# A change to a kernel

A Trainium2 kernel in Tile for eight cores. Each change is traced through the code before it is run; then its result is given, and at the end why.

## The inputs

From the reference program:

~~~python
D_MODEL = 2048
BATCH = 1
SEQ = 256
DEPTH = 2
CHUNK = 64
A_HEADS = 8
A_HEAD_DIM = 128
IDX_HEADS = 16
IDX_DIM = 64
TOPK_MAX = 256
Q_BLOCK = 128
B_HEADS = 16
B_KV_HEADS = 2
B_HEAD_DIM = 64
WINDOW = 128
WIN_CHUNKS = WINDOW // CHUNK
D_FF = 4 * D_MODEL
N_BUCKETS = 32
MAX_DISTANCE = 128
EPS = 1e-6
A_WIDTH = A_HEADS * A_HEAD_DIM
B_WIDTH = B_HEADS * B_HEAD_DIM
B_KV_WIDTH = B_KV_HEADS * B_HEAD_DIM
IN_SPLITS = (A_WIDTH, A_WIDTH, A_WIDTH, IDX_HEADS * IDX_DIM, IDX_DIM, IDX_HEADS, B_WIDTH, B_KV_WIDTH, B_KV_WIDTH)
IN_WIDTH = sum(IN_SPLITS)
kernel_name = "hybrid_dsa_swa_gated_trunk"
_drawn_inputs = setup_float32
def setup_float32(seed: int = 0) -> dict:
    key = jax.random.key(0)
    ks = jax.random.split(key, 13)
    f32 = jnp.float32
    def w(k, shape, fan_in):
        return jax.random.normal(k, shape, f32) * (fan_in ** -0.5)
    return {
        "x": jax.random.normal(ks[0], (BATCH, SEQ, D_MODEL), f32),
        "w_in": w(ks[1], (DEPTH, D_MODEL, IN_WIDTH), D_MODEL),
        "w_gate": w(ks[2], (DEPTH, D_MODEL, 2 * D_MODEL), D_MODEL),
        "w_branch_a": w(ks[3], (DEPTH, A_WIDTH, D_MODEL), A_WIDTH),
        "w_branch_b": w(ks[4], (DEPTH, B_WIDTH, D_MODEL), B_WIDTH),
        "w_out": w(ks[5], (DEPTH, D_MODEL, D_MODEL), D_MODEL),
        "w_up": w(ks[6], (DEPTH, D_MODEL, D_FF), D_MODEL),
        "w_down": w(ks[7], (DEPTH, D_FF, D_MODEL), D_FF),
        "norm_mix": 1.0 + 0.02 * jax.random.normal(ks[8], (DEPTH, D_MODEL), f32),
        "norm_mlp": 1.0 + 0.02 * jax.random.normal(ks[9], (DEPTH, D_MODEL), f32),
        "sinks": 0.5 * jax.random.normal(ks[10], (DEPTH, B_HEADS), f32),
        "rel_bias": 0.1 * jax.random.normal(ks[11], (N_BUCKETS, A_HEADS + B_HEADS), f32),
        "final_norm": 1.0 + 0.02 * jax.random.normal(ks[12], (D_MODEL,), f32),
    }
def setup_float32(seed=0):
    import zlib
    import numpy as np
    out = dict(_drawn_inputs(seed))
    spreads = {}
    factors = {'sinks': 8.0, 'rel_bias': 3.303, 'final_norm': 2.921}
    for name, (base, spread) in spreads.items():
        noise = np.random.default_rng([zlib.crc32(name.encode()), seed]).standard_normal(out[name].shape)
        drawn = base * np.exp(spread * noise) if base else spread * noise
        out[name] = __import__('jax').numpy.asarray(drawn.astype(out[name].dtype))
    for name, factor in factors.items():
        out[name] = (out[name] * factor).astype(out[name].dtype)
    return out
def setup_inputs():
    return {k: jnp.asarray(v).astype(jnp.bfloat16) for k, v in setup_float32(0).items()}
~~~

## The kernel

This version passes the check below.

~~~python
import numpy as np
import concourse.bass as bass
import ml_dtypes
from concourse import mybir
BF = mybir.dt.bfloat16
F32 = mybir.dt.float32
ALU = mybir.AluOpType
ACT = mybir.ActivationFunctionType
AX = mybir.AxisListType
RG = [list(range(8))]
CORES = ("core_a", "core_b", "hbm")
NEG = -1.0e30
TAKEN = -3.0e38
EPS = 1e-6
DEPTH = 2
D = 2048
def input_shard_spec():
    return {
        "w_branch_a": (None, None, CORES),
        "w_branch_b": (None, None, CORES),
        "w_out": (None, None, CORES),
        "w_up": (None, None, CORES),
        "w_down": (None, CORES, None),
        "norm_mlp": (None, CORES),
        "sinks": (None, CORES),
        "final_norm": (CORES,),
    }
def _bucket_onehot():
    rel = np.arange(127, -256, -1)
    n = np.abs(rel)
    large = np.full_like(n, 8)
    for t in (12, 16, 23, 32, 46, 64, 91):
        large += n >= t
    bucket = np.where(n < 8, n, large) + np.where(rel > 0, 16, 0)
    return (bucket[None, :] == np.arange(32)[:, None]).astype(np.float32)
def _admissible():
    c = np.arange(256) // 64
    return np.where(c[None, :] <= c[:, None], 0.0, NEG).astype(np.float32)
STARTUP = (
    "aP1 bP1 aSC bSC aP2a BT aTA aH*6 bP2a aKB bTA xH*6 aP2b xH*2 aS1 xH*2 bP2b aTE aV bV aS1x aS2 bH*2 aS3 bH*2 aG0 bH*2 aE0 "
    "bTE aD1 bG0 aD1x aD2 aD3 bE0 bS1 aG1 bS1x bS2 aE1 bS3 bD1 bG1 bD1x bE1 bD2 bD3 aBR aBX bBR bBX aO1 aO2 bO1 bO2 "
    "aU0 aU1 aU2 aU3 bU0 bU1 bU2 bU3"
)
SECOND = (
    "aN0 aN1 aN2 aN3 bN0 bN1 aM1 bN2 aM2 bN3 aP1 aSC aKB aP2a bM1 aTA aH*4 aP2b bM2 aH*4 aS1 aV aH*4 aS1x aS2 aS3 aG0 aE0 aH*4 "
    "aTE bP1 bSC bP2a aD1 aG1 aD1x aE1 aD2 aD3 bTA bH*2 bP2b bH*4 bS1 bV bH*2 bS1x bH*2 bS2 bS3 bH*2 aBR bH*4 bTE aBX "
    "bG0 bE0 aO1 bD1 bG1 aO2 bD1x bE1 bD2 bD3 aU0 bBR bBX aU1 aU2 bO1 aU3 bO2 aN0 aN1 bU0 aN2 bU1 aN3 bU2 aM1 bU3 aM2 bN0 aM3 "
    "bN1 bN2 bN3 bM1 bM2 bM3"
)
def _tokens(text):
    for t in text.split():
        name, _, n = t.partition("*")
        for _ in range(int(n or 1)):
            if name[0] == "x":
                yield "a" + name[1:]
                yield "b" + name[1:]
            else:
                yield name
def kernel(tc, ins, outs):
    nc = tc.nc
    out = outs[0]
    pid = nc.partition_id()
    bf = ml_dtypes.bfloat16
    def coll(outs, stream):
        outs = outs if isinstance(outs, list) else [outs]
        return tc.collective(replica_groups=RG, shared_outs=outs, sems=len(outs), stream=stream)
    def send(cc, out_ap, in_ap, slot=0, **pattern):
        recv = cc.sems[slot]
        inc = cc.remote_dma_broadcast_einops(out_ap, in_ap, remote_sem=recv, **pattern)
        cc.wait_inc(recv, inc, acquire=[out_ap])
    onehot_d = nc.inline_tensor(_bucket_onehot().astype(bf), name="onehot")
    adm_d = nc.inline_tensor(_admissible(), name="adm")
    ident_d = nc.inline_tensor(np.eye(128, dtype=np.float32), name="identity")
    sel_d = nc.inline_tensor(np.tile(np.eye(16, dtype=np.float32), (8, 8)), name="selsum")
    with (
        tc.sbuf_pool(name="cst", bufs=1) as cst,
        tc.sbuf_pool(name="wts", bufs=1) as wts,
        tc.sbuf_pool(name="wk", bufs=1) as wk,
        tc.psum_pool(name="ps", bufs=1) as ps,
        tc.tile_pool(name="dr", bufs=1, space=bass.MemoryType.DRAM) as dr,
    ):
        wdmas = []
        def wload(out_ap, in_ap):
            inst = nc.sync.dma_start(out=out_ap, in_=in_ap)
            depth = 4 if len(wdmas) < 26 else 3
            if len(wdmas) >= depth:
                tc.add_manual_dep(
                    inst.ins,
                    wdmas[-depth].ins.name,
                    mybir.DependencyInfo(mybir.DependencyClass.Sync, mybir.DependencyReason.DATA),
                    reason="pace weights",
                )
            wdmas.append(inst)
        def mmtile(name):
            return ps.tile([128, 512], F32, tag="mm", bufs=4, name=name)
        def attile(name):
            return ps.tile([128, 512], F32, tag="at", bufs=2, name=name)
        def tptile(name, dt=F32):
            return ps.tile([128, 512 if dt == F32 else 1024], dt, tag="tp", bufs=2, name=name)
        xo = []
        for b in range(2):
            t = wk.tile([128, 256], BF, tag=f"xo{b}", bufs=1, name=f"xo{b}")
            nc.sync.dma_start(out=t[:], in_=ins["x"][0, 128 * b : 128 * b + 128, bass.ds(pid * 256, 256)])
            xo.append(t)
        identf = cst.tile([128, 128], F32, name="identf")
        nc.scalar.dma_start(out=identf[:], in_=ident_d[:, :])
        gsb = cst.tile([128, 8], BF, name="gsb")
        def load_gain_mix(l):
            with nc.allow_non_contiguous_dma("small gains"):
                nc.scalar.dma_start(
                    out=gsb[:, 4 * l : 4 * l + 2], in_=ins["norm_mix"][l, bass.ds(pid * 256, 256)].rearrange("(k p) -> p k", p=128)
                )
        load_gain_mix(0)
        identb = cst.tile([128, 128], BF, name="identb")
        nc.vector.tensor_copy(identb[:], identf[:])
        gs = cst.tile([128, 8], F32, name="gs")
        onesf = cst.tile([128, 128], F32, name="onesf")
        nc.vector.memset(onesf[:], 1.0)
        onesb = cst.tile([128, 128], BF, name="onesb")
        nc.vector.memset(onesb[:], 1.0)
        nhalf = cst.tile([128, 1], F32, name="nhalf")
        nc.vector.memset(nhalf[:], -0.5)
        W = [dict() for _ in range(DEPTH)]
        def krows(ap):
            return ap.rearrange("(k p) c -> p k c", p=128)
        def kload(t, src, pieces):
            n = t.shape[1] // pieces
            for i in range(pieces):
                wload(t[:, n * i : n * i + n, :], krows(src(128 * n * i, 128 * n * i + 128 * n)))
        def load_idx(l):
            w_in = ins["w_in"]
            w = W[l]
            w["ki"] = wts.tile([128, 16, 144], BF, name="wki")
            kload(w["ki"][:, :, 64:144], lambda r0, r1: w_in[l, r0:r1, 4096:4176], 2)
            w["qi"] = wts.tile([128, 16, 128], BF, name="wqi")
            kload(w["qi"], lambda r0, r1: w_in[l, r0:r1, bass.ds(pid * 128 + 3072, 128)], 4)
        def load_att(l):
            w_in = ins["w_in"]
            w = W[l]
            w["tm"] = wts.tile([128, 16, 192], BF, name="wtm")
            for nm, off in (("qa", 0), ("ka", 1024), ("qb", 4176), ("kb", 5200), ("va", 2048)):
                if nm == "kb":
                    w["kb"] = wts.tile([128, 16, 128], BF, name="wkb")
                    kload(w["kb"][:, :, 0:64], lambda r0, r1: w_in[l, r0:r1, bass.ds((pid // 4) * 64 + off, 64)], 2)
                    continue
                if nm == "va":
                    t = w["tm"][:, :, 0:128]
                else:
                    t = w[nm] = wts.tile([128, 16, 128], BF, name="w" + nm)
                kload(t, lambda r0, r1: w_in[l, r0:r1, bass.ds(pid * 128 + off, 128)], 4)
                if l == 0 and nm == "ka":
                    bias_read()
            kload(w["tm"][:, :, 128:192], lambda r0, r1: w_in[l, r0:r1, bass.ds((pid // 4) * 64 + 5328, 64)], 2)
        def load_gate(l):
            w = W[l]
            for nm, off in (("ga", 0), ("gb", 2048)):
                w[nm] = wts.tile([128, 16, 256], BF, name="w" + nm)
                kload(w[nm], lambda r0, r1: ins["w_gate"][l, r0:r1, bass.ds(pid * 256 + off, 256)], 4)
        def load_branch(l):
            w = W[l]
            for nm, key in (("a", "w_branch_a"), ("b", "w_branch_b")):
                w[nm] = wts.tile([128, 8, 256], BF, name="wbr" + nm)
                kload(w[nm], lambda r0, r1: ins[key][l, r0:r1, :], 2)
        def load_out(l):
            w = W[l]
            w["o"] = wts.tile([128, 16, 256], BF, name="wout")
            kload(w["o"], lambda r0, r1: ins["w_out"][l, r0:r1, :], 4)
        def load_up(l):
            W[l]["up"] = []
            for i in range(4):
                t = wts.tile([128, 16, 256], BF, tag="mlp", bufs=8, name=f"wup{i}")
                kload(t, lambda r0, r1: ins["w_up"][l, r0:r1, 256 * i : 256 * i + 256], 4)
                W[l]["up"].append(t)
        def load_dn(l):
            W[l]["dn"] = []
            for i in range(4):
                t = wts.tile([128, 8, 512], BF, tag="mlp", bufs=8, name=f"wdn{i}")
                kload(t, lambda r0, r1: ins["w_down"][l, r0:r1, 512 * i : 512 * i + 512], 4)
                W[l]["dn"].append(t)
        KV = []
        kv = dict(
            kiz=cst.tile([128, 2, 256], BF, name="kiz"),
            kbz=cst.tile([128, 2, 256], BF, name="kbz"),
            ka=cst.tile([128, 256], BF, name="ka"),
            va=[cst.tile([128, 128], BF, name=f"va{b}") for b in range(2)],
            vb=[cst.tile([128, 2, 64], BF, name=f"vb{b}") for b in range(2)],
            vmix=cst.tile([128, 2, 64], BF, name="vmix"),
        )
        KV = [kv, kv]
        def zero_kv(l):
            for nm in ("kiz", "kbz"):
                nc.vector.memset(KV[l][nm][64:128, 0, :], 0.0)
                nc.vector.memset(KV[l][nm][0:64, 1, :], 0.0)
        C = {}
        def consts():
            ohb = wk.tile([32, 383], BF, tag="ohb", bufs=1, name="ohb")
            nc.scalar.dma_start(out=ohb[:], in_=onehot_d[:, :])
            tab = cst.tile([32, 24], BF, name="tab")
            nc.scalar.dma_start(out=tab[:], in_=ins["rel_bias"][:, :])
            C["raw"] = (ohb, tab)
        def consts_late():
            with nc.allow_non_contiguous_dma("small gains"):
                for l in range(2):
                    if l > 0:
                        load_gain_mix(l)
                    nc.scalar.dma_start(
                        out=gsb[:, 4 * l + 2 : 4 * l + 4], in_=ins["norm_mlp"][l, :].rearrange("(k p) -> p k", p=128)
                    )
            small = wk.tile([1, 512], BF, tag="small", bufs=1, name="small")
            nc.scalar.dma_start(out=small[0:1, 0:4], in_=ins["sinks"][:, :].rearrange("(o l) h -> o (l h)", o=1))
            nc.scalar.dma_start(out=small[0:1, 256:512], in_=ins["final_norm"][:].rearrange("(o c) -> o c", o=1))
            C["selsum"] = selsum = cst.tile([128, 128], F32, name="selsum")
            nc.scalar.dma_start(out=selsum[:], in_=sel_d[:, :])
            C["adm"] = []
            for b in range(2):
                t = cst.tile([16, 256], F32, name=f"adm{b}")
                nc.scalar.dma_start(out=t[:], in_=adm_d[bass.ds(pid * 16 + 128 * b, 16), :])
                C["adm"].append(t)
            C["small"] = small
        def consts2():
            ohb, tab = C["raw"]
            tab3 = cst.tile([32, 3], BF, name="tab3")
            nc.vector.tensor_copy(tab3[:, 0:1], tab[:, bass.ds(pid, 1)])
            nc.vector.tensor_copy(tab3[:, 1:3], tab[:, bass.ds(pid * 2 + 8, 2)])
            vps = tptile("vps")
            nc.tensor.matmul(vps[0:3, 0:383], tab3[:], ohb[:], start=True, stop=True)
            vrow = wk.tile([3, 384], BF, tag="vrow", bufs=1, name="vrow")
            nc.vector.tensor_copy(vrow[:, 0:383], vps[0:3, 0:383])
            nc.vector.memset(vrow[:, 383:384], 0.0)
            C["vrow"] = vrow
        def consts3():
            small = C["small"]
            nc.vector.tensor_copy(gs[:, 2:8], gsb[:, 2:8])
            sps = tptile("sps")
            nc.tensor.matmul(sps[:, 0:4], onesb[0:1, :], small[0:1, 0:4], start=True, stop=True)
            C["sink"] = sink = cst.tile([128, 4], F32, name="sink")
            nc.scalar.copy(sink[:], sps[:, 0:4])
            fps = tptile("fps")
            nc.tensor.matmul(fps[:, 0:256], onesb[0:1, :], small[0:1, 256:512], start=True, stop=True)
            C["gfin"] = gfin = cst.tile([128, 256], F32, name="gfin")
            nc.scalar.copy(gfin[:], fps[:, 0:256])
        def bias_write():
            C["BB"] = [cst.tile([128, 2, 128], BF, name=f"BB{b}") for b in range(2)]
            C["vdr"] = vdr = dr.tile([3, 384], BF, name="vdr")
            nc.gpsimd.dma_start(out=vdr[:, :], in_=C["vrow"][:])
        def bias_read():
            vdr = C["vdr"]
            C["rev"] = []
            for i in range(3):
                base = vdr[i : i + 1, 0:1]
                rev = wk.tile([128, 256], BF, tag="rev", bufs=3, name="rev")
                nc.sync.dma_start(out=rev[:], in_=bass.AP(base.tensor, i * 384, [[1, 128], [1, 256]]))
                C["rev"].append(rev)
        def bias_tables():
            G = []
            for i in range(3):
                t = cst.tile([128, 256], BF, name=f"G{i}")
                nc.scalar.copy(t[:], C["rev"][i][:, ::-1])
                G.append(t)
            C["G"] = G
            for b in range(2):
                for h in range(2):
                    t = C["BB"][b]
                    nc.scalar.copy(t[:, h, :], G[1 + h][:, 128:256])
                    if b == 1:
                        nc.scalar.copy(t[0:64, h, 64:128], G[1 + h][0:64, 64:128])
                    else:
                        nc.scalar.activation(t[0:64, h, 64:128], G[1 + h][0:64, 64:128], ACT.Copy, scale=0.0, bias=NEG)
        xres = [cst.tile([128, 2, 128], F32, name=f"xres{b}") for b in range(2)]
        def bc_from(col, b, name):
            diag = wk.tile([128, 128], F32, tag="diag", bufs=2, name="diag")
            nc.vector.tensor_scalar(diag[:], identf[:], col[:], None, op0=ALU.mult)
            p = tptile("bcp")
            nc.tensor.matmul(p[:, 0:128], onesf[:], diag[:], start=True, stop=True)
            t = wk.tile([128, 128], F32, tag=f"{name}{b}", bufs=1, name=name)
            nc.scalar.copy(t[:], p[:, 0:128])
            return t
        def bct(t, n):
            return t[:].unsqueeze(1).to_broadcast([128, n, 128])
        def mean_eps(ss, b):
            ms = wk.tile([128, 1], F32, tag=f"ms{b}", bufs=2, name="ms")
            nc.vector.tensor_scalar(ms[:], ss[:], 1.0 / D, EPS, op0=ALU.mult, op1=ALU.add)
            return ms
        class Chain:
            pass
        def pub_tiles(b):
            return (
                wk.tile([128, 8, 256], BF, tag=f"ev{b}", bufs=3, name="xall"),
                wk.tile([128, 8, 2], BF, tag=f"sall{b}", bufs=2, name="sall"),
            )
        def pub_x(cc, slot, b, ev, gcols, update):
            xsend = wk.tile([128, 256], BF, tag=f"xsend{b}", bufs=1, name="xsend")
            for j in range(2):
                update(j)
                nc.vector.tensor_scalar(
                    xsend[:, 128 * j : 128 * j + 128], xres[b][:, j, :], gcols[:, j : j + 1], None, op0=ALU.mult
                )
            send(cc, ev[:], xsend[:], slot, repeat="R p f -> S p R f")
            sq = wk.tile([128, 2, 128], BF, tag=f"xsq{b}", bufs=1, name="xsq")
            nc.scalar.activation(sq[:], xres[b][:], ACT.Square)
            return sq
        def pub_s(cc, slot, b, sall, sq):
            sp = tptile("sqp")
            for j in range(2):
                nc.tensor.matmul(sp[:, 0:1], sq[:, j, :], onesb[:, 0:1], start=j == 0, stop=j == 1)
            ssend = wk.tile([128, 2], BF, tag=f"sqsend{b}", bufs=1, name="sqsend")
            nc.vector.tensor_copy(ssend[:, 0:1], sp[:, 0:1])
            nc.vector.tensor_tensor(out=ssend[:, 1:2], in0=sp[:, 0:1], in1=ssend[:, 0:1], op=ALU.subtract)
            send(cc, sall[:], ssend[:], slot, repeat="R p f -> S p R f")
        def first_exchange():
            tiles = [pub_tiles(b) for b in range(2)]
            with coll([t[:] for pair in tiles for t in pair], "s0") as cc:
                sqs = []
                for b in range(2):
                    tp = tptile("xrt", BF)
                    for j in range(2):
                        nc.tensor.transpose(tp[:, 128 * j : 128 * j + 128], xo[b][:, 128 * j : 128 * j + 128], identb[:])
                    sqs.append(
                        pub_x(
                            cc, 2 * b, b, tiles[b][0], gs[:, 0:2],
                            lambda j: nc.vector.tensor_copy(xres[b][:, j, :], tp[:, 128 * j : 128 * j + 128]),
                        )
                    )
                for b in range(2):
                    pub_s(cc, 2 * b + 1, b, tiles[b][1], sqs[b])
            return tiles
        def xslice(ev, kt):
            return ev[:, kt // 2, 128 * (kt % 2) : 128 * (kt % 2) + 128]
        def sumsq(sall, b):
            ss = wk.tile([128, 1], F32, tag=f"ss{b}", bufs=2, name="ss")
            nc.vector.tensor_reduce(ss[:], sall, axis=AX.XY, op=ALU.add)
            return ss
        def chain(b):
            nk = 128 * (b + 1)
            tok = slice(128 * b, 128 * b + 128)
            ev, sall = first[b]
            for l in range(DEPTH):
                last = l == DEPTH - 1
                w, kv = W[l], KV[l]
                x = ev
                def tcols(p, dst, wt):
                    for kt in range(16):
                        nc.tensor.matmul(
                            p[:, 128 * dst : 128 * dst + 128], wt[:, kt, 0:128], xslice(x, kt), start=kt == 0, stop=kt == 15
                        )
                if b == 0:
                    nc.vector.tensor_copy(w["ki"][:, :, 0:64], w["ki"][:, :, 64:128])
                ss = sumsq(sall[:], b)
                ms = mean_eps(ss, b)
                rstd = wk.tile([128, 1], F32, tag=f"rstd{b}", bufs=1, name="rstd")
                nc.gpsimd.tensor_tensor(out=rstd[:], in0=ms[:], in1=nhalf[:], op=ALU.pow)
                pA = mmtile("pA")
                tcols(pA, 0, w["ki"])
                tcols(pA, 1, w["qi"])
                qi = wk.tile([128, 128], BF, tag=f"qi{b}", bufs=1, name="qi")
                nc.scalar.copy(qi[:], pA[:, 128:256])
                rbc = bc_from(rstd, b, "rbc")
                for kt in range(16):
                    nc.tensor.matmul(
                        pA[:, 256:272], xslice(x, kt), w["ki"][:, kt, 128:144], start=kt == 0, stop=kt == 15
                    )
                for h in range(2):
                    r = slice(64 * h, 64 * h + 64)
                    nc.vector.tensor_tensor(out=kv["kiz"][r, h, tok], in0=pA[r, 0:128], in1=rbc[r, :], op=ALU.mult)
                w2 = wk.tile([128, 2], F32, tag=f"w2{b}", bufs=1, name="w2")
                nc.vector.tensor_copy(w2[:], pA[:, bass.ds(pid * 2 + 256, 2)])
                if b == 1:
                    load_after("idx", l)
                yield "P1"
                def values():
                    pT = mmtile("pT")
                    for kt in range(16):
                        nc.tensor.matmul(pT[:, 0:192], xslice(x, kt), w["tm"][:, kt, :], start=kt == 0, stop=kt == 15)
                    nc.scalar.activation(kv["va"][b][:], pT[:, 0:128], ACT.Copy, scale=rstd[:])
                    for h in range(2):
                        nc.scalar.activation(kv["vb"][b][:, h, :], pT[:, 128:192], ACT.Copy, scale=rstd[:])
                    if b == 1:
                        nc.gpsimd.tensor_copy(kv["vmix"][0:64], kv["vb"][1][0:64])
                        nc.gpsimd.tensor_copy(kv["vmix"][64:128], kv["vb"][0][64:128])
                def scores():
                    srecv = wk.tile([128, nk], F32, tag=f"srecv{b}", bufs=1, name="srecv")
                    with coll(srecv[:], f"s{b}") as cc:
                        psc = attile("psc")
                        for h in range(2):
                            nc.tensor.matmul(
                                psc[:, 256 * h : 256 * h + nk], qi[:], kv["kiz"][:, h, 0:nk], start=True, stop=True
                            )
                        s0 = wk.tile([128, nk], F32, tag="scr", bufs=5, name="s0")
                        nc.vector.tensor_scalar(s0[:], psc[:, 0:nk], 0.0, w2[:, 0:1], op0=ALU.max, op1=ALU.mult)
                        r1 = wk.tile([128, nk], F32, tag="scr", bufs=5, name="r1")
                        nc.scalar.activation(r1[:], psc[:, 256 : 256 + nk], ACT.Relu)
                        ssend = wk.tile([128, nk], F32, tag=f"ssend{b}", bufs=1, name="ssend")
                        nc.vector.scalar_tensor_tensor(ssend[:], r1[:], w2[:, 1:2], s0[:], op0=ALU.mult, op1=ALU.add)
                        send(cc, srecv[:], ssend[:], rearrange="R (S a) c -> S (R a) c")
                    return srecv
                def top_a(srecv):
                    pss = attile("pss")
                    nc.tensor.matmul(pss[:, 0:nk], C["selsum"][:], srecv[:], start=True, stop=True)
                    wkt = wk.tile([16, nk], F32, tag=f"topk{b}", bufs=1, name="topk")
                    nc.vector.tensor_tensor(out=wkt[:], in0=pss[0:16, 0:nk], in1=C["adm"][b][:, 0:nk], op=ALU.add)
                    return wkt
                def top_b(wkt):
                    mask = wk.tile([128, nk], BF, tag=f"mask{b}", bufs=1, name="mask")
                    with coll(mask[:], f"s{b}") as cc:
                        msend = wk.tile([16, nk], BF, tag=f"msend{b}", bufs=1, name="msend")
                        nc.vector.tensor_scalar(msend[:], wkt[:], -2.0e38, NEG, op0=ALU.is_gt, op1=ALU.mult)
                        send(cc, mask[:], msend[:], repeat="R a c -> S (R a) c")
                    gm = wk.tile([128, nk], BF, tag=f"gm{b}", bufs=1, name="gm")
                    return mask, gm
                def gate_part(i):
                    nm = ("ga", "gb")[i]
                    pG = mmtile("pG")
                    for j in range(2):
                        for kt in range(16):
                            nc.tensor.matmul(
                                pG[:, 128 * j : 128 * j + 128],
                                w[nm][:, kt, 128 * j : 128 * j + 128],
                                xslice(x, kt),
                                start=kt == 0,
                                stop=kt == 15,
                            )
                    return pG
                def gate_evict(i, pG):
                    zr = wk.tile([128, 2, 128], BF, tag="scr", bufs=5, name="zr")
                    nc.vector.tensor_tensor(
                        out=zr[:], in0=pG[:, 0:256].rearrange("p (k t) -> p k t", k=2), in1=bct(rbc, 2), op=ALU.mult
                    )
                    nc.scalar.activation(
                        gt[:, 256 * i : 256 * i + 256], zr[:].rearrange("p k t -> p (k t)"), ACT.Tanh, scale=0.5
                    )
                def attproj(i):
                    pB = mmtile("pB")
                    if i == 0:
                        tcols(pB, 0, w["qa"])
                        tcols(pB, 1, w["ka"])
                        nc.vector.scalar_tensor_tensor(qa[:], pB[:, 0:128], 128.0**-0.5, rbc[:], op0=ALU.mult, op1=ALU.mult)
                        nc.vector.tensor_tensor(out=kv["ka"][:, tok], in0=pB[:, 128:256], in1=rbc[:], op=ALU.mult)
                    else:
                        tcols(pB, 0, w["qb"])
                        tcols(pB, 1, w["kb"])
                        nc.vector.scalar_tensor_tensor(qb[:], pB[:, 0:128], 64.0**-0.5, rbc[:], op0=ALU.mult, op1=ALU.mult)
                        for h in range(2):
                            r = slice(64 * h, 64 * h + 64)
                            nc.vector.tensor_tensor(out=kv["kbz"][r, h, tok], in0=pB[r, 128:256], in1=rbc[r, :], op=ALU.mult)
                def swa1():
                    pl = attile("pl")
                    if b == 0:
                        for h in range(2):
                            nc.tensor.matmul(
                                pl[:, 128 * h : 128 * h + 128], qb[:], kv["kbz"][:, h, 0:128], start=True, stop=True
                            )
                    else:
                        for h in range(2):
                            c = 128 * h
                            nc.tensor.matmul(pl[0:64, c : c + 64], qb[:, 0:64], kv["kbz"][:, h, 128:192], start=True, stop=True)
                            nc.tensor.matmul(pl[0:64, c + 64 : c + 128], qb[:, 0:64], kv["kbz"][:, h, 64:128], start=True, stop=True)
                            nc.tensor.matmul(pl[64:128, c : c + 128], qb[:, 64:128], kv["kbz"][:, h, 128:256], start=True, stop=True)
                    L = wk.tile([128, 2, 128], F32, tag="scr", bufs=5, name="Lb")
                    nc.vector.tensor_tensor(
                        out=L[:], in0=pl[:, 0:256].rearrange("p (h k) -> p h k", h=2), in1=C["BB"][b][:], op=ALU.add
                    )
                    mx = wk.tile([128, 2], F32, tag=f"mx{b}", bufs=1, name="mx")
                    nc.vector.tensor_reduce(mx[:], L[:], axis=AX.X, op=ALU.max)
                    sk = C["sink"][:, 2 * l : 2 * l + 2]
                    nc.vector.tensor_tensor(out=mx[:], in0=mx[:], in1=sk, op=ALU.max)
                    nm = wk.tile([128, 2], F32, tag=f"nm{b}", bufs=1, name="nm")
                    nc.vector.tensor_scalar(nm[:], mx[:], -1.0, None, op0=ALU.mult)
                    Pb = wk.tile([128, 2, 128], BF, tag=f"Pb{b}", bufs=1, name="Pb")
                    sm = wk.tile([128, 2], F32, tag=f"sm{b}", bufs=1, name="sm")
                    for h in range(2):
                        nc.scalar.activation(
                            Pb[:, h, :], L[:, h, :], ACT.Exp, bias=nm[:, h : h + 1], accum_out=sm[:, h : h + 1]
                        )
                    ds = wk.tile([128, 2], F32, tag=f"ds{b}", bufs=1, name="ds")
                    nc.vector.tensor_tensor(out=ds[:], in0=sk, in1=mx[:], op=ALU.subtract)
                    es = wk.tile([128, 2], F32, tag=f"es{b}", bufs=1, name="es")
                    nc.scalar.activation(es[:], ds[:], ACT.Exp)
                    return Pb, sm, es
                def swa1x(Pb, sm, es):
                    nc.vector.tensor_tensor(out=sm[:], in0=sm[:], in1=es[:], op=ALU.add)
                    nc.vector.reciprocal(sm[:], sm[:])
                    for h in range(2):
                        nc.vector.tensor_scalar(Pb[:, h, :], Pb[:, h, :], sm[:, h : h + 1], None, op0=ALU.mult)
                    return Pb
                def swa2(Pb):
                    tpb = tptile("tpb", BF)
                    for h in range(2):
                        nc.tensor.transpose(tpb[:, 128 * h : 128 * h + 128], Pb[:, h, :], identb[:])
                    PT = wk.tile([128, 256], BF, tag=f"PTb{b}", bufs=1, name="PTb")
                    nc.vector.tensor_copy(PT[:], tpb[:, 0:256])
                    return PT
                def swa3(PT):
                    po = attile("pob")
                    if b == 0:
                        for h in range(2):
                            nc.tensor.matmul(
                                po[:, 128 * h : 128 * h + 128], kv["vb"][0][:].rearrange("p a d -> p (a d)"),
                                PT[:, 128 * h : 128 * h + 128], start=True, stop=True,
                            )
                    else:
                        for h in range(2):
                            for cc, v in ((0, kv["vmix"]), (1, kv["vb"][1])):
                                c = 128 * h + 64 * cc
                                nc.tensor.matmul(
                                    po[:, c : c + 64], v[:].rearrange("p a d -> p (a d)"), PT[:, c : c + 64], start=True, stop=True
                                )
                    for h in range(2):
                        r = slice(64 * h, 64 * h + 64)
                        nc.scalar.copy(osend[r, 128:256], po[r, 128 * h : 128 * h + 128])
                def dsa1(mask, gm):
                    nc.vector.tensor_tensor(out=gm[:], in0=mask[:], in1=C["G"][0][:, 256 - nk : 256], op=ALU.add)
                    pa = attile("pa")
                    nc.tensor.matmul(pa[:, 0:nk], qa[:], kv["ka"][:, 0:nk], start=True, stop=True)
                    nL = wk.tile([128, nk], F32, tag="scr", bufs=5, name="nL")
                    nmx = wk.tile([128, 1], F32, tag=f"nmx{b}", bufs=1, name="nmx")
                    nc.vector.tensor_tensor_reduce(
                        out=nL[:], in0=pa[:, 0:nk], in1=gm[:], scale=-1.0, scalar=3.0e38, op0=ALU.add, op1=ALU.min,
                        accum_out=nmx[:],
                    )
                    Pa = wk.tile([128, nk], BF, tag=f"Pa{b}", bufs=1, name="Pa")
                    sa = wk.tile([128, 1], F32, tag=f"sa{b}", bufs=1, name="sa")
                    nc.scalar.activation(Pa[:], nL[:], ACT.Exp, bias=nmx[:], scale=-1.0, accum_out=sa[:])
                    return Pa, sa
                def dsa1x(Pa, sa):
                    nc.vector.reciprocal(sa[:], sa[:])
                    nc.vector.tensor_scalar(Pa[:], Pa[:], sa[:], None, op0=ALU.mult)
                    return Pa
                def dsa2(Pa):
                    tpa = tptile("tpa", BF)
                    for j in range(b + 1):
                        nc.tensor.transpose(tpa[:, 128 * j : 128 * j + 128], Pa[:, 128 * j : 128 * j + 128], identb[:])
                    PTa = wk.tile([128, nk], BF, tag=f"PTa{b}", bufs=1, name="PTa")
                    nc.vector.tensor_copy(PTa[:], tpa[:, 0:nk])
                    return PTa
                def dsa3(PTa):
                    ev = wk.tile([128, 8, 256], BF, tag=f"ev{b}", bufs=3, name="oall")
                    with coll(ev[:, :, 0:256], f"s{b}") as cc:
                        poa = attile("poa")
                        for j in range(b + 1):
                            nc.tensor.matmul(
                                poa[:, 0:128], kv["va"][j][:], PTa[:, 128 * j : 128 * j + 128], start=j == 0, stop=j == b
                            )
                        nc.scalar.copy(osend[:, 0:128], poa[:, 0:128])
                        send(cc, ev[:, :, 0:256], osend[:], repeat="R p f -> S p R f")
                    return ev
                qa = wk.tile([128, 128], BF, tag=f"qa{b}", bufs=1, name="qa")
                qb = wk.tile([128, 128], BF, tag=f"qb{b}", bufs=1, name="qb")
                gt = wk.tile([128, 512], BF, tag=f"gt{b}", bufs=1, name="gt")
                osend = wk.tile([128, 256], BF, tag=f"osend{b}", bufs=1, name="osend")
                subs = {}
                def strand_top():
                    s = scores()
                    yield "SC"
                    t = top_a(s)
                    yield "TA"
                    for r in range(8):
                        m8 = wk.tile([16, 8], F32, tag=f"m8{b}", bufs=2, name="m8")
                        nc.vector.max(m8[:], t[:])
                        yield "H"
                        nc.vector.match_replace(t[:], m8[:], t[:], TAKEN)
                        yield "H"
                    subs["mask"] = top_b(t)
                    yield "TE"
                    pend = dsa1(*subs["mask"])
                    yield "D1"
                    Pa = dsa1x(*pend)
                    yield "D1x"
                    PTa = dsa2(Pa)
                    yield "D2"
                    subs["o"] = dsa3(PTa)
                    yield "D3"
                def strand_swa():
                    attproj(0)
                    yield "P2a"
                    attproj(1)
                    yield "P2b"
                    pend = swa1()
                    yield "S1"
                    Pb = swa1x(*pend)
                    yield "S1x"
                    PT = swa2(Pb)
                    yield "S2"
                    swa3(PT)
                    yield "S3"
                def strand_val():
                    values()
                    if b == 1:
                        load_after("att", l)
                    yield "V"
                def strand_dup():
                    if b == 0:
                        nc.scalar.copy(w["kb"][:, :, 64:128], w["kb"][:, :, 0:64])
                    yield "KB"
                def strand_gate():
                    for i in range(2):
                        pG = gate_part(i)
                        if b == 1 and i == 1:
                            load_after("gate", l)
                        yield f"G{i}"
                        gate_evict(i, pG)
                        yield f"E{i}"
                for strand in (strand_top(), strand_swa(), strand_gate(), strand_val(), strand_dup()):
                    strands[b].append(strand)
                yield "FORK"
                o = subs["o"]
                ev = wk.tile([128, 8, 256], BF, tag=f"ev{b}", bufs=3, name="mall")
                pm = mmtile("pm")
                for i, nm in ((1, "b"), (0, "a")):
                    for j in range(2):
                        for k in range(8):
                            nc.tensor.matmul(
                                pm[:, 256 * i + 128 * j : 256 * i + 128 * j + 128],
                                w[nm][:, k, 128 * j : 128 * j + 128],
                                o[:, k, 128 * i : 128 * i + 128],
                                start=k == 0,
                                stop=k == 7,
                            )
                yield "BR"
                with coll(ev[:, :, 0:256], f"s{b}") as cc:
                    ma = wk.tile([128, 256], F32, tag="scr", bufs=5, name="ma")
                    mb = wk.tile([128, 256], F32, tag="scr", bufs=5, name="mb")
                    nc.vector.scalar_tensor_tensor(mb[:], gt[:, 256:512], 1.0, pm[:, 256:512], op0=ALU.add, op1=ALU.mult)
                    nc.vector.scalar_tensor_tensor(ma[:], gt[:, 0:256], 1.0, pm[:, 0:256], op0=ALU.add, op1=ALU.mult)
                    msend = wk.tile([128, 256], BF, tag=f"mgsend{b}", bufs=1, name="mgsend")
                    nc.vector.tensor_tensor(out=msend[:], in0=ma[:], in1=mb[:], op=ALU.add)
                    send(cc, ev[:, :, 0:256], msend[:], repeat="R p f -> S p R f")
                if b == 1:
                    load_after("branch", l)
                yield "BX"
                x2, sall = pub_tiles(b)
                with coll([x2[:], sall[:]], f"s{b}") as cc:
                    px = mmtile("px")
                    for j in range(2):
                        for kt in range(16):
                            nc.tensor.matmul(
                                px[:, 128 * j : 128 * j + 128],
                                w["o"][:, kt, 128 * j : 128 * j + 128],
                                xslice(ev, kt),
                                start=kt == 0,
                                stop=kt == 15,
                            )
                    sq = pub_x(
                        cc, 0, b, x2, gs[:, 4 * l + 2 : 4 * l + 4],
                        lambda j: nc.vector.scalar_tensor_tensor(
                            xres[b][:, j, :], px[:, 128 * j : 128 * j + 128], 0.5, xres[b][:, j, :], op0=ALU.mult, op1=ALU.add
                        ),
                    )
                    if b == 1:
                        load_after("out", l)
                    yield "O1"
                    pub_s(cc, 1, b, sall, sq)
                yield "O2"
                u = wk.tile([128, 8, 128], BF, tag=f"u{b}", bufs=1, name="u")
                for i in range(4):
                    pu = mmtile("pu")
                    for cidx in range(2):
                        for kt in range(16):
                            nc.tensor.matmul(
                                pu[:, 128 * cidx : 128 * cidx + 128],
                                w["up"][i][:, kt, 128 * cidx : 128 * cidx + 128],
                                xslice(x2, kt),
                                start=kt == 0,
                                stop=kt == 15,
                            )
                    if i == 1:
                        ms = mean_eps(sumsq(sall[:], b), b)
                        r2 = wk.tile([128, 1], F32, tag=f"r2{b}", bufs=1, name="r2")
                        nc.vector.reciprocal(r2[:], ms[:])
                        if not last:
                            r2bc = bc_from(r2, b, "r2bc")
                        else:
                            tp = tptile("xtp2")
                            for j in range(2):
                                nc.tensor.transpose(tp[:, 128 * j : 128 * j + 128], xres[b][:, j, :], identf[:])
                            xtok = wk.tile([128, 256], F32, tag=f"xtok{b}", bufs=1, name="xtok")
                            nc.scalar.copy(xtok[:], tp[:, 0:256])
                    ru = wk.tile([128, 256], BF, tag="ru", bufs=2, name="ru")
                    nc.scalar.activation(ru[:], pu[:, 0:256], ACT.Relu)
                    nc.vector.tensor_tensor(
                        out=u[:, 2 * i : 2 * i + 2, :].rearrange("p c t -> p (c t)"), in0=ru[:], in1=ru[:], op=ALU.mult
                    )
                    if b == 1 and i == 3:
                        load_after("up", l)
                    yield f"U{i}"
                dsend = wk.tile([128, 2, 1024], BF, tag="dsend", bufs=1, name="dsend")
                def down(i):
                    half, base = i // 2, 4 * (i % 2)
                    pd = mmtile("pd")
                    for cidx in range(4):
                        owner = base + cidx
                        col = 256 * (owner % 2) + 128 * half
                        for k in range(8):
                            nc.tensor.matmul(
                                pd[:, 128 * cidx : 128 * cidx + 128],
                                w["dn"][owner // 2][:, k, col : col + 128],
                                u[:, k, :],
                                start=k == 0,
                                stop=k == 7,
                            )
                    nc.scalar.copy(dsend[:, half, 128 * base : 128 * base + 512], pd[:])
                ev = wk.tile([128, 2, 8, 128], BF, tag=f"ev{b}", bufs=3, name="dall")
                for i in range(4):
                    if i % 2 == 0:
                        down(i)
                    else:
                        half = i // 2
                        with coll(ev[:, half], f"{'st'[half]}{b}") as cc:
                            down(i)
                            send(cc, ev[:, half], dsend[:, half, :], rearrange="R p (S f) -> S p R f")
                    if b == 1 and i == 3:
                        load_after("dn", l)
                    yield f"N{i}"
                if not last:
                    dall = ev
                    ev, sall = pub_tiles(b)
                    with coll([ev[:], sall[:]], f"s{b}") as cc:
                        py = mmtile("py")
                        for j in range(2):
                            for r in range(8):
                                nc.tensor.matmul(
                                    py[:, 128 * j : 128 * j + 128], identb[:], dall[:, j, r, :], start=r == 0, stop=r == 7
                                )
                        def update(j):
                            t = wk.tile([128, 128], F32, tag="scr", bufs=5, name="yt")
                            nc.vector.tensor_tensor(out=t[:], in0=py[:, 128 * j : 128 * j + 128], in1=r2bc[:], op=ALU.mult)
                            nc.vector.tensor_tensor(out=xres[b][:, j, :], in0=xres[b][:, j, :], in1=t[:], op=ALU.add)
                        sq = pub_x(cc, 0, b, ev, gs[:, 4:6], update)
                        yield "M1"
                        pub_s(cc, 1, b, sall, sq)
                    yield "M2"
                    continue
                py = mmtile("py")
                for j in range(2):
                    for r in range(8):
                        nc.tensor.matmul(
                            py[:, 128 * j : 128 * j + 128], ev[:, j, r, :], identb[:],
                            start=r == 0, stop=r == 7,
                        )
                yield "M1"
                fe = wk.tile([128, 8, 258], BF, tag=f"ev{b}", bufs=3, name="fall")
                with coll(fe[:], f"s{b}") as cc:
                    xf = wk.tile([128, 256], F32, tag="scr", bufs=5, name="xf")
                    nc.vector.scalar_tensor_tensor(xf[:], py[:, 0:256], r2[:], xtok[:], op0=ALU.mult, op1=ALU.add)
                    fsend = wk.tile([128, 258], BF, tag=f"fsend", bufs=1, name="fsend")
                    sq = wk.tile([128, 256], BF, tag="scr", bufs=5, name="fsq")
                    fss = wk.tile([128, 1], F32, tag="fss", bufs=1, name="fss")
                    nc.scalar.activation(sq[:], xf[:], ACT.Square, accum_out=fss[:])
                    nc.vector.tensor_tensor(out=fsend[:, 0:256], in0=xf[:], in1=C["gfin"][:], op=ALU.mult)
                    nc.vector.tensor_copy(fsend[:, 256:257], fss[:])
                    nc.vector.tensor_tensor(out=fsend[:, 257:258], in0=fss[:], in1=fsend[:, 256:257], op=ALU.subtract)
                    send(cc, fe[:], fsend[:], repeat="R p f -> S p R f")
                yield "M2"
                ms = mean_eps(sumsq(fe[:, :, 256:258], b), b)
                rf = wk.tile([128, 1], F32, tag=f"rstd{b}", bufs=1, name="rf")
                nc.gpsimd.tensor_tensor(out=rf[:], in0=ms[:], in1=nhalf[:], op=ALU.pow)
                ot = wk.tile([128, 8, 256], BF, tag="dsend", bufs=1, name="ot")
                rows = out[0, 128 * b : 128 * b + 128, :]
                nc.vector.tensor_scalar(ot[:, 0:4], fe[:, 0:4, 0:256], rf[:], None, op0=ALU.mult)
                nc.sync.dma_start(out=rows[:, 0:1024], in_=ot[:, 0:4].rearrange("p r c -> p (r c)"))
                if b == 0:
                    nc.vector.tensor_scalar(ot[:, 4:8], fe[:, 4:8, 0:256], rf[:], None, op0=ALU.mult)
                    nc.sync.dma_start(out=rows[:, 1024:2048], in_=ot[:, 4:8].rearrange("p r c -> p (r c)"))
                else:
                    nc.vector.tensor_scalar(ot[:, 4:6], fe[:, 4:6, 0:256], rf[:], None, op0=ALU.mult)
                    nc.scalar.activation(ot[:, 6:8], fe[:, 6:8, 0:256], ACT.Copy, scale=rf[:])
                    nc.scalar.dma_start(out=rows[:, 1024:2048], in_=ot[:, 4:8].rearrange("p r c -> p (r c)"))
                yield "M3"
        def load_after(what, l):
            if l + 1 < DEPTH:
                LOADS[what](l + 1)
        LOADS = dict(idx=load_idx, att=load_att, gate=load_gate, branch=load_branch, out=load_out, up=load_up, dn=load_dn)
        strands = [[], []]
        chains = [chain(0), chain(1)]
        STRAND_OF = {}
        for i, names in enumerate(
            ("SC TA H TE D1 D1x D2 D3", "P2a P2b S1 S1x S2 S3", "G0 E0 G1 E1", "V", "KB")
        ):
            for n in names.split():
                STRAND_OF[n] = i
        def advance(token):
            b, name = "ab".index(token[0]), token[1:]
            if name in STRAND_OF:
                if not strands[b]:
                    assert next(chains[b]) == "FORK"
                g = strands[b][STRAND_OF[name]]
            else:
                if name == "BR":
                    for s in strands[b]:
                        assert next(s, None) in (None, "KB")
                    strands[b].clear()
                g = chains[b]
            got = next(g)
            assert got == name, (token, got)
        with tc.manual_schedule(
            engines={
                mybir.EngineType.PE,
                mybir.EngineType.Activation,
                mybir.EngineType.DVE,
                mybir.EngineType.Pool,
                mybir.EngineType.SP,
            }
        ):
            consts()
            nc.vector.tensor_copy(gs[:, 0:2], gsb[:, 0:2])
            first = first_exchange()
            consts2()
            consts_late()
            bias_write()
            zero_kv(0)
            load_idx(0)
            load_att(0)
            load_gate(0)
            load_branch(0)
            load_out(0)
            load_up(0)
            load_dn(0)
            for token in _tokens(STARTUP):
                if token == "BT":
                    bias_tables()
                    continue
                advance(token)
                if token == "bSC":
                    consts3()
            for token in _tokens(SECOND):
                advance(token)
~~~

## The check

Each version is built for the chip and then run in the instruction-level simulator with its race detector on. The run must end, and the outputs must be finite and agree with the reference within bounds. A version can fail by a data race, a semaphore race, a deadlock, NaN or inf, wrong values, a read of memory that it has not written, or a refusal by the build. The simulator fills memory that was never written with NaN and refuses most reads of bytes that still belong to an earlier tile. Tile gives a tile its slot at its first write; tiles of one tag take their slots in the order in which the code first writes them, while other ready work may be reordered; a deadlock over slots is found when the kernel is built.

## Change 1, to the kernel above

~~~diff
--- before.py
+++ after.py
@@ -37,15 +37,15 @@
     c = np.arange(256) // 64
     return np.where(c[None, :] <= c[:, None], 0.0, NEG).astype(np.float32)
 STARTUP = (
-    "aP1 bP1 aSC bSC aP2a BT aTA aH*6 bP2a aKB bTA xH*6 aP2b xH*2 aS1 xH*2 bP2b aTE aV bV aS1x aS2 bH*2 aS3 bH*2 aG0 bH*2 aE0 "
-    "bTE aD1 bG0 aD1x aD2 aD3 bE0 bS1 aG1 bS1x bS2 aE1 bS3 bD1 bG1 bD1x bE1 bD2 bD3 aBR aBX bBR bBX aO1 aO2 bO1 bO2 "
-    "aU0 aU1 aU2 aU3 bU0 bU1 bU2 bU3"
+    "aP1 aSC bP1 aTA bSC aH*3 aKB aH*4 aP2a BT bTA aH bH aH bH aH bH aH bH bP2a bH aH*2 bH aH bH*2 aP2b bH aH bH*2 "
+    "aH bH bP2b aS1 aTE bH*4 aS1x aD1 aV bTE bV bS1 aG0 aS2 bG0 aD1x aD2 aS3 bS1x aD3 aE0 bD1 bE0 bS2 bD1x aG1 bD2 "
+    "bS3 aE1 bD3 aBR bG1 aBX bE1 bBR bBX aO1 aO2 bO1 aU0 bO2 aU1 aU2 bU0 aU3 bU1 bU2 bU3 aN0 aN1 aN2 aN3 bN0 bN1 "
 )
 SECOND = (
-    "aN0 aN1 aN2 aN3 bN0 bN1 aM1 bN2 aM2 bN3 aP1 aSC aKB aP2a bM1 aTA aH*4 aP2b bM2 aH*4 aS1 aV aH*4 aS1x aS2 aS3 aG0 aE0 aH*4 "
-    "aTE bP1 bSC bP2a aD1 aG1 aD1x aE1 aD2 aD3 bTA bH*2 bP2b bH*4 bS1 bV bH*2 bS1x bH*2 bS2 bS3 bH*2 aBR bH*4 bTE aBX "
-    "bG0 bE0 aO1 bD1 bG1 aO2 bD1x bE1 bD2 bD3 aU0 bBR bBX aU1 aU2 bO1 aU3 bO2 aN0 aN1 bU0 aN2 bU1 aN3 bU2 aM1 bU3 aM2 bN0 aM3 "
-    "bN1 bN2 bN3 bM1 bM2 bM3"
+    "aM1 bN2 aM2 bN3 aP1 aSC bM1 aP2a aTA aH*4 aKB bM2 aH*6 aP2b aH bP1 aS1 aH*2 bP2a bSC aH*3 bP2b aV aS1x aTE bS1 "
+    "bTA bH aG0 bH aD1 bH*2 aD1x aS2 bG0 bH aD2 aS3 bH aD3 bH*3 bV bH*2 aE0 bH*5 bTE aG1 aE1 aBR bS1x aBX bS2 bS3 "
+    "bD1 bE0 bD1x bD2 bD3 aO1 bG1 bE1 aO2 bBR bBX aU0 aU1 bO1 aU2 aU3 bO2 bU0 bU1 aN0 bU2 bU3 aN1 bN0 aN2 aN3 bN1 "
+    "bN2 bN3 aM1 aM2 bM1 bM2 aM3 bM3 "
 )
 def _tokens(text):
     for t in text.split():
@@ -682,8 +682,7 @@
                     if b == 1 and i == 3:
                         load_after("up", l)
                     yield f"U{i}"
-                dsend = wk.tile([128, 2, 1024], BF, tag="dsend", bufs=1, name="dsend")
-                def down(i):
+                def down(i, dsend):
                     half, base = i // 2, 4 * (i % 2)
                     pd = mmtile("pd")
                     for cidx in range(4):
@@ -697,16 +696,17 @@
                                 start=k == 0,
                                 stop=k == 7,
                             )
-                    nc.scalar.copy(dsend[:, half, 128 * base : 128 * base + 512], pd[:])
+                    nc.scalar.copy(dsend[:, 128 * base : 128 * base + 512], pd[:])
                 ev = wk.tile([128, 2, 8, 128], BF, tag=f"ev{b}", bufs=3, name="dall")
                 for i in range(4):
                     if i % 2 == 0:
-                        down(i)
+                        dsend = wk.tile([128, 1024], BF, tag="dsend", bufs=2, name="dsend")
+                        down(i, dsend)
                     else:
                         half = i // 2
                         with coll(ev[:, half], f"{'st'[half]}{b}") as cc:
-                            down(i)
-                            send(cc, ev[:, half], dsend[:, half, :], rearrange="R p (S f) -> S p R f")
+                            down(i, dsend)
+                            send(cc, ev[:, half], dsend[:], rearrange="R p (S f) -> S p R f")
                     if b == 1 and i == 3:
                         load_after("dn", l)
                     yield f"N{i}"
@@ -753,7 +753,7 @@
                 ms = mean_eps(sumsq(fe[:, :, 256:258], b), b)
                 rf = wk.tile([128, 1], F32, tag=f"rstd{b}", bufs=1, name="rf")
                 nc.gpsimd.tensor_tensor(out=rf[:], in0=ms[:], in1=nhalf[:], op=ALU.pow)
-                ot = wk.tile([128, 8, 256], BF, tag="dsend", bufs=1, name="ot")
+                ot = wk.tile([128, 8, 256], BF, tag=f"ev{b}", bufs=3, name="ot")
                 rows = out[0, 128 * b : 128 * b + 128, :]
                 nc.vector.tensor_scalar(ot[:, 0:4], fe[:, 0:4, 0:256], rf[:], None, op0=ALU.mult)
                 nc.sync.dma_start(out=rows[:, 0:1024], in_=ot[:, 0:4].rearrange("p r c -> p (r c)"))
~~~

### Trace

1. The hunks, in diff order.
 - `STARTUP` and `SECOND`: the token order changes. `aN0`..`aN3 bN0 bN1` move into `STARTUP`. Touched: issue order on PE, Activation, DVE and Pool, PSUM tags `mm` (4), `at` (2), `tp` (2), SBUF tags `scr` (5) and `ev{b}` (3) among others, streams `s0 s1 t0 t1`, and the places of `load_after`, `BT` and `consts3`.
 - `down(i, dsend)`: the staging tile becomes a parameter, and the copy drops its `half` index.
 - `dsend`: one `[128, 2, 1024]` tile with `bufs=1` becomes a `[128, 1024]` tile per half with `bufs=2`, and the send reads `dsend[:]`.
 - `ot`: moves from tag `dsend` to `ev{b}`.

2. Do the tokens match the generators? `advance` asserts `got == name`. `strand_top` yields `H` 16 times.
 - STARTUP a: 3+4 = 7, four alternating = 11, `aH*2` = 13, then 14, 15, 16. `aTE` follows.
 - STARTUP b: four alternating = 4, then 5, 6, 8, 9, 11, 12, and `bH*4` = 16 before `bTE`.
 - SECOND a: 4+6+1+2+3 = 16 before `aTE`. SECOND b: 1+1+2+1+1+3+2+5 = 16 before `bTE`.
 - The strands run in order: a has P2a P2b S1 S1x S2 S3, G0 E0 G1 E1, V and KB in both lists, and b has the same without KB. At `BR` the test `next(s, None) in (None, "KB")` accepts b's untouched dup strand, which copies nothing for b. E1, S3, D3 and V all precede `BR` for both chains.
 - Chain a goes BR BX O1 O2 U0-U3 N0-N3 in STARTUP, then M1 M2 P1. Chain b stops STARTUP at N1 and resumes at `bN2`, then N3 M1 M2 P1. Adjacent string lines end in a space, so no token is glued. The assertions hold.

3. Are names in `C` set before use? `aTA` now precedes `bSC`, after which `consts3` runs. `top_a` needs `C["selsum"]` and `C["adm"]`, both set in `consts_late()` before the token loop. `C["sink"]` is first read at `aS1`, long after `bSC`. `gs[:, 2:8]` is first read at `aO1`. `BT` needs `C["rev"]`, made in `load_att(0)`, and runs before `aS1` and `aD1`. Closed.

4. Data between the strands and the chains.
 - `bSC` reads `kiz[:, h, 0:256]`: `aP1` and `bP1` precede it in both lists. `aSC` before `bP1` reads only 0:128.
 - `aKB` fills columns 64:128 of `wkb` before `aP2b` and `bP2b` in both lists.
 - `bD1` reads all of `ka`: `aP2a` and `bP2a` come first. `bS1` reads `kbz`: `aP2b` and `bP2b` come first.
 - `dsa3` sends all of `osend`, so S3 must precede D3: `aS3 bS1x aD3`, `bS3 aE1 bD3`, `aS3 bH aD3`, `bS2 bS3 bD1 ... bD3`. S3 and D3 read `vb` and `va`: `aV` and `bV` come first each time, and `bV` writes `vmix`.
 - `KV = [kv, kv]` is shared by the layers. All of b's layer-0 readers, the last being `bD3`, lie in STARTUP, while a's layer-1 `aP1` is in SECOND. Closed.

5. Could a weight load on SP wait on something later? `bV` triggers `load_att(1)`, whose slots need the layer-0 users of `wtm wqa wka wqb wkb` done. P2a and P2b of both chains, `aKB` and `aV` all precede `bV`. `bG1` follows `aG1`, `bBX` follows `aBR`, `bO1` follows `aO1`, `bU3` follows `aU3`, `bN3` follows `aN3`. Each use in layer 1 comes after its load is traced. `mlp` has 8 slots for four `wup` and four `wdn`, and layer 1 takes them after the layer-0 readers. No backward wait.

6. PSUM slots. `at` and `tp` tiles are filled and drained inside one token. `mm` tiles live across tokens only as `pG` (G to E), `pm` (BR to BX) and the last `py` (M1 to M2).
 - SECOND stretch, in order of first write: `aG0`, `bG0`, `bV`, `aG1`, `aBR`. `aE0` precedes `aG1`, so the slot of `aG0` is free. `bE0` lies before `aO1` (`bD1 bE0 bD1x bD2 bD3 aO1`). `bG1` comes after `bV` has drained. At most three are live.
 - STARTUP stretch: `aG0 bG0 aE0 bE0 aG1 aE1 aBR bG1 aBX bE1` has at most two live.
 - `scr` tiles (`s0 r1 zr Lb nL ma mb yt xf fsq`) are all consumed within their token. Every slot request waits only on instructions earlier in the trace, so no cycle arises.

7. Collectives held across a yield: O1 to O2, and layer-0 M1 to M2. Does another collective open in between? `bO1 aU0 bO2`, `aM1 bN2 aM2` (N2 is even and opens none), `bM1 aP2a aTA aH*4 aKB bM2`, `aO1 bG1 bE1 aO2`, `bO1 aU2 aU3 bO2`: none opens one. Within a stream the order is still that of its own chain, and all cores run the same list. Closed.

8. The `dsend` change. Does each half send its own data? At i=0 a tile is made and `down(0, dsend)` writes columns 0:512 (`base` 0). At i=1 `base` is 4 and `down` writes 512:1024 of the same tile, then `dsend[:]` of [128, 1024] goes out with `(S f)`, S=8 and f=128, into `ev[:, 0]`. At i=2 a new tile is made, and i=3 sends it to `ev[:, 1]`. All 1024 columns are written before the send, and the name is a generator local, kept across the yield.
 - Slots across chains in SECOND: `aN0`=T0 in 0; `aN1` sends it; `bN0`=T1 in 1; `aN2`=T2 in 0, T0's send being earlier; `aN3` sends it; `bN1` sends T1; `bN2`=T3 comes after both sends. In layer 0 a uses 0 and 1, `bN0` uses 0 after a's first send, and `bN2` uses 1 after `aN3`. No request waits for a later send.
 - Bytes: 2 x 2048 = 4096 per partition, as with 1 x 4096 before.

9. `ot` in `ev{b}`. Rotation per chain: xall 0, oall 1, mall 2, x2 0, dall 1, xall 2, oall 0, mall 1, x2 2, dall 0, fall 1, ot 2. Does `ot` fall on a live tile? Slot 2 held the second x2, last read by the `pu` matmuls at U3, before M3. `fe`, which `ot` is computed from, is in slot 1, so the two do not overlap. `ot` is 4096 B and the tag's largest, `fe`, is 8 x 258 x 2 = 4128 B, so nothing grows. Earlier entries: xall must be free at O1 (last read at G1, before BR), oall at N1 (last read at BR), mall at M1 (last read at O1). A late remote write into slot 2 is excluded because `send` calls `cc.wait_inc(recv, inc, acquire=[out_ap])` for x2.

10. Remaining single-slot tags. `fsend` and `fss`: `aM2` precedes `bM2`, with the send traced between. `rstd{b}`: reused at layer-1 P1 after V, and at M3. `r2{b}`: U1 to M2. `sall{b}` has two slots with readers at P1 and U1. `dsend` is no longer shared with `ot`, so `bM3` does not wait on a's output DMA. The last copy of `ot` for b is split between VectorE and ScalarE into disjoint ranges, as before.

11. Weighing. No step left a fault. The arithmetic is unchanged, and only order and staging tiles move. The riskiest new access is the per-half `dsend` shared between the chains at `aN1 bN0 aN2 aN3 bN1`. The line `dsend = wk.tile([128, 1024], BF, tag="dsend", bufs=2, name="dsend")` closes it, with each reuse falling after the send that frees the slot. The forecast is a pass.

Verdict before the run: it passes the check (chance of passing: 93 in 100).

### Result

The version passed the check.

## Why change 1 passed

A near version deadlocked:

~~~text
concourse.bass_interp.DeadlockException: Deadlock detected!
Tile dsend_3292 (needed by I-3327, InstTensorCopy from kernel.py::700) is waiting for a slot of tag 'dsend' (without tag= or offset=, a tile's tag is its name) of pool 'wk' (bufs=1); all of that tag's slots are held by dsend_3146.
Tile pd_3438 (needed by I-3439, InstMatmult from kernel.py::693) is waiting for a slot of tag 'mm' of pool 'ps' (bufs=4); all of that tag's slots are held by pd_3294, pd_3328, pd_3364, pd_3402.
If the tiles on a line above must be live at the same time, raise bufs= for their tag or give some of them another tag.
[cut]
~~~

From that version to this one:

~~~diff
--- before.py
+++ after.py
@@ -683,6 +683,5 @@
                         load_after("up", l)
                     yield f"U{i}"
-                dsend = wk.tile([128, 2, 1024], BF, tag="dsend", bufs=1, name="dsend")
-                def down(i):
+                def down(i, dsend):
                     half, base = i // 2, 4 * (i % 2)
                     pd = mmtile("pd")
@@ -698,14 +697,15 @@
                                 stop=k == 7,
                             )
-                    nc.scalar.copy(dsend[:, half, 128 * base : 128 * base + 512], pd[:])
+                    nc.scalar.copy(dsend[:, 128 * base : 128 * base + 512], pd[:])
                 ev = wk.tile([128, 2, 8, 128], BF, tag=f"ev{b}", bufs=3, name="dall")
                 for i in range(4):
                     if i % 2 == 0:
-                        down(i)
+                        dsend = wk.tile([128, 1024], BF, tag="dsend", bufs=2, name="dsend")
+                        down(i, dsend)
                     else:
                         half = i // 2
                         with coll(ev[:, half], f"{'st'[half]}{b}") as cc:
-                            down(i)
-                            send(cc, ev[:, half], dsend[:, half, :], rearrange="R p (S f) -> S p R f")
+                            down(i, dsend)
+                            send(cc, ev[:, half], dsend[:], rearrange="R p (S f) -> S p R f")
                     if b == 1 and i == 3:
                         load_after("dn", l)
@@ -754,5 +754,5 @@
                 rf = wk.tile([128, 1], F32, tag=f"rstd{b}", bufs=1, name="rf")
                 nc.gpsimd.tensor_tensor(out=rf[:], in0=ms[:], in1=nhalf[:], op=ALU.pow)
-                ot = wk.tile([128, 8, 256], BF, tag="dsend", bufs=1, name="ot")
+                ot = wk.tile([128, 8, 256], BF, tag=f"ev{b}", bufs=3, name="ot")
                 rows = out[0, 128 * b : 128 * b + 128, :]
                 nc.vector.tensor_scalar(ot[:, 0:4], fe[:, 0:4, 0:256], rf[:], None, op0=ALU.mult)
~~~

The order is where it could most easily have broken. In layer 1 `SECOND` runs `aN0 bU2 bU3 aN1 bN0 aN2 aN3 bN1`, so chain b starts its down projection while chain a still has a half to send. The near version has the same token lists.

There, `tag="dsend", bufs=1` gave one tile for both halves, held from `aN0` to the send in `aN3`. The message fits this: after `pd_3294` come 32 matmuls, then copy I-3327, which is `bN0` asking for `dsend_3292`; `dsend_3146` is chain a's. The scalar copies of `aN2` and `aN3` are traced behind I-3327 under `tc.manual_schedule`, so the release never comes. `pd_3294, pd_3328, pd_3364, pd_3402` are likely `bN0 aN2 aN3 bN1`, which fill the four `mm` slots, and `pd_3438` is `bN2`.

What holds here is `dsend = wk.tile([128, 1024], BF, tag="dsend", bufs=2, name="dsend")`. The tile of `aN0` is released by the send in `aN1`, `bN0` takes the other slot, and `aN2` reuses the first. Halving, with the 4096-byte `ot` moved off the tag, keeps 2 x 2048 = 4096 bytes. The rule, that under `tc.manual_schedule` a slot request must not wait on work traced behind it on its engine, comes from the message and the code. In the original kernel every `aN` of a layer preceded that layer's `bN0`.

On a chip. No chip run of this version is shown, and a pass in the simulator leaves that open.

The trace in hindsight. The forecast was right. Step 8 decided it: it walked `aN0 aN1 bN0 aN2 aN3 bN1 bN2` over two slots and found each reuse after a traced send, which is the order that blocked the near version. Recounted: 16 `H` per chain in both lists, 4096 bytes for `dsend`, 4128 for `fe`, `ot` in slot 2 after the second x2. The pass settles the slot doubts of steps 5, 6 and 9 in the build.

To carry over. When a token order is changed so that two chains interleave around a shared staging tag, list for each slot request the traced instruction that frees the slot, and check that neither it nor anything it waits for lies behind the request on the request's engine.
